# A change to a kernel

A Trainium2 kernel in raw Bass. Each change is traced through the code before it is run; then its result is given, and at the end why.

## The inputs

From the reference program:

~~~python
D_MODEL = 1024
BATCH = 1
SEQ = 256
DEPTH = 1
DEC_BATCH = 8
DEC_SEQ = 16
PAST_LEN = 128
CHUNK = 64
D_MIX = D_MODEL
D_RET = D_MIX // 2
D_CONV = D_MIX - D_RET
N_RET_HEADS = 4
HEAD_DIM = D_RET // N_RET_HEADS
CONV_W = 3
N_EXPERTS = 32
TOP_K = 4
D_FF = D_MODEL
SWIGLU_LIMIT = 7.0
SWIGLU_ALPHA = 1.702
ROPE_BASE = 10000.0
LN_EPS = 1e-5
GN_EPS = 1e-5
MOE_BLOCK = 128
DEEPNORM_ALPHA = (2.0 * DEPTH) ** 0.25
DEEPNORM_BETA = (8.0 * DEPTH) ** -0.25
D_IN_PROJ = 4 * D_RET + 3 * D_CONV
kernel_name = "hybrid_retention_shortconv_moe_step"
_drawn_inputs = setup_inputs
def setup_inputs(seed: int = 0) -> dict:
    key = jax.random.key(seed)
    ks = jax.random.split(key, 24)
    f32 = jnp.float32
    nrm = lambda k, shape, scale: jax.random.normal(k, shape, f32) * scale
    return {
        "x_prompt": nrm(ks[0], (BATCH, SEQ, D_MODEL), 1.0),
        "x_sample": nrm(ks[1], (DEC_BATCH, DEC_SEQ, D_MODEL), 1.0),
        "state_retention": nrm(ks[2], (DEPTH, DEC_BATCH, N_RET_HEADS, HEAD_DIM, HEAD_DIM), 0.3),
        "state_conv": nrm(ks[3], (DEPTH, DEC_BATCH, CONV_W - 1, D_CONV), 1.0),
        "w_in": nrm(ks[4], (DEPTH, D_MODEL, D_IN_PROJ), D_MODEL ** -0.5),
        "beta_ret": 1.0 + nrm(ks[5], (DEPTH, D_RET), 0.02),
        "beta_conv": 1.0 + nrm(ks[6], (DEPTH, D_CONV), 0.02),
        "conv_w": nrm(ks[7], (DEPTH, CONV_W, D_CONV), CONV_W ** -0.5),
        "conv_b": nrm(ks[8], (DEPTH, D_CONV), 0.02),
        "w_out": nrm(ks[9], (DEPTH, D_MIX, D_MODEL), D_MIX ** -0.5 * DEEPNORM_BETA),
        "ln1_g": 1.0 + nrm(ks[10], (DEPTH, D_MODEL), 0.02),
        "ln1_b": nrm(ks[11], (DEPTH, D_MODEL), 0.02),
        "w_router": nrm(ks[12], (DEPTH, D_MODEL, N_EXPERTS), D_MODEL ** -0.5),
        "b_router": nrm(ks[13], (DEPTH, N_EXPERTS), 0.01),
        "w_gu": nrm(ks[14], (DEPTH, N_EXPERTS, D_MODEL, 2 * D_FF), D_MODEL ** -0.5),
        "b_gu": nrm(ks[15], (DEPTH, N_EXPERTS, 2 * D_FF), 0.01),
        "w_down": nrm(ks[16], (DEPTH, N_EXPERTS, D_FF, D_MODEL), D_FF ** -0.5 * DEEPNORM_BETA),
        "b_down": nrm(ks[17], (DEPTH, N_EXPERTS, D_MODEL), 0.01),
        "ln2_g": 1.0 + nrm(ks[18], (DEPTH, D_MODEL), 0.02),
        "ln2_b": nrm(ks[19], (DEPTH, D_MODEL), 0.02),
    }
def setup_inputs(seed=0):
    import zlib
    import numpy as np
    out = dict(_drawn_inputs(seed))
    spreads = {}
    factors = {'beta_ret': 4.618,
     'beta_conv': 3.648,
     'conv_b': 3.727,
     'b_router': 3.477,
     'b_gu': 8.0,
     'b_down': 8.0,
     'ln2_g': 2.895,
     'ln2_b': 2.841}
    for name, (base, spread) in spreads.items():
        noise = np.random.default_rng([zlib.crc32(name.encode()), seed]).standard_normal(out[name].shape)
        drawn = base * np.exp(spread * noise) if base else spread * noise
        out[name] = __import__('jax').numpy.asarray(drawn.astype(out[name].dtype))
    for name, factor in factors.items():
        out[name] = (out[name] * factor).astype(out[name].dtype)
    return out
~~~

## The kernel

This version passes the check below. Parts that the changes do not touch are left out, as marked.

~~~python
import math
from contextlib import ExitStack
import numpy as np
import concourse.bass as bass
from concourse import mybir
F32 = mybir.dt.float32
BF16 = mybir.dt.bfloat16
F32R = mybir.dt.float32r
I32 = mybir.dt.int32
U32 = mybir.dt.uint32
ALU = mybir.AluOpType
ACT = mybir.ActivationFunctionType
AXX = mybir.AxisListType.X
D = 1024
KC = D // 128
SEQ, STREAMS, STEP = 256, 8, 16
PAST = 128
T = SEQ + STREAMS * STEP
NT = T // 128
PT = SEQ // 128
DR = 512
H, HD = 4, 128
DC = 512
CT = DC // 128
# ... lines 25 to 37 left out
RING = 12
WIDE = 16
# ... lines 40 to 51 left out
LATE = tuple(range(WIDE, WIDE + 4))
# ... lines 53 to 91 left out
    same = (p[None, :] // STEP) == (p[:, None] // STEP)
# ... lines 93 to 99 left out
def build(nc, x_tok, x_t, s_ret, conv_in, w_in, w_out, chan, beta_ret, ln1, ln2, w_router, b_router,
          w_gu, b_gu, w_down, b_down, consts, mconsts, dmask, y_out, retp_out, rets_out, conv_out):
    carry = constants()[3]
    es = ExitStack()
    with es:
        def sb(name, shape, dt=F32, ctx=es):
            return ctx.enter_context(nc.sbuf_tensor(name, shape, dt))
        def sem(name):
            return es.enter_context(nc.semaphore(name))
# ... lines 109 to 132 left out
        minus_half = sb("minus_half", [128, H])
        ln1_t = sb("ln1_t", [128, 2, KC])
        ident = cst[:, C_ID:C_ID + 128]
        banks = es.enter_context(nc.psum_tensor("bank", [128, 8, 512], F32))
        bank = [banks[:, i, :] for i in range(8)]
# ... lines 138 to 146 left out
        vv = sb("vv", [128, NT, DR], ctx=mix)
        zu = sb("zu", [128, CT * (ZW + CW)], ctx=mix)
        st0 = sb("st0", [128, H, STREAMS * HD], ctx=mix)
        kk = sb("kk", [128, NT, DR], ctx=mix)
        tmp = sb("tmp", [128, 2, DR], ctx=mix)
# ... lines 152 to 157 left out
        cin = sb("cin", [128, CT, STREAMS, 2], ctx=mix)
        ust = sb("ust", [128, CT, 2 + 2 * STREAMS], ctx=mix)
        gst = sb("gst", [128, NT, H, 6], ctx=mix)
        gmv = sb("gmv", [128, NT, H, 2], ctx=mix)
        gve = sb("gve", [128, NT, H], ctx=mix)
        grs = sb("grs", [128, NT, H], ctx=mix)
# ... lines 164 to 187 left out
        scores = hflat[:, 0:H * 512].rearrange("p (h n) -> p h n", h=H)
        qmask = hflat[:, H * 512:H * 512 + 1024]
# ... lines 190 to 224 left out
        side_again = {j: sem(f"side_again{j}") for j in (LATE[0], LATE[2], LATE[3])}
        piece_used = sem("piece_used")
        first_in = [sem(f"first_in{k}") for k in range(4)]
        xt_in, x_in, cst_in, mcst_in, dm_in, st_in = map(sem, ("xt_in", "x_in", "cst_in", "mcst_in", "dm_in", "st_in"))
        chan_in, bias_in, ln1_in, ln2_in, router_in = map(sem, ("chan_in", "bias_in", "ln1_in", "ln2_in", "router_in"))
        y_stored, retp_stored, conv_stored = map(sem, ("y_stored", "retp_stored", "conv_stored"))
        rets_stored = [sem(f"rets_stored{h}") for h in range(H)]
# ... lines 232 to 234 left out
        bias_split = sem("bias_split")
        x_hi_ready, x_lo_ready, w_hi_ready, w_lo_ready, half_used = map(
            sem, ("x_hi_ready", "x_lo_ready", "w_hi_ready", "w_lo_ready", "half_used"))
        tok_mm, rotated, v_out, g_sig, g_out = map(sem, ("tok_mm", "rotated", "v_out", "g_sig", "g_out"))
        qk_t, qk_t_out = sem("qk_t"), sem("qk_t_out")
        score_mm, score_out = sem("score_mm"), sem("score_out")
        qm_ready, qm_used = sem("qm_ready"), sem("qm_used")
        chan_mm, c_out, u_out, conv_ready = map(sem, ("chan_mm", "c_out", "u_out", "conv_ready"))
        gn_var, gn_rstd, o_free, o_ready_m = map(sem, ("gn_var", "gn_rstd", "o_free", "o_ready_m"))
        kd_ready, stp_mm, stp_out = sem("kd_ready"), sem("stp_mm"), sem("stp_out")
        vm_ready, sts_mm, sts_out = sem("vm_ready"), sem("sts_mm"), sem("sts_out")
        ust_out, tap_ready = sem("ust_out"), sem("tap_ready")
# ... lines 247 to 269 left out
        comb_mm, y_added = sem("comb_mm"), sem("y_added")
        out_ready_v, y_shift, y_scaled, y_gained = map(sem, ("out_ready_v", "y_shift", "y_scaled", "y_gained"))
# ... lines 272 to 277 stand in the diff
        def room(n):
            return ring[:, n, :] if n < RING else old_rooms[:, n - RING, :]
        def out_words(n, c):
            return mixer_room(IN_PIECES + 2 * n + c // 4), slice((c % 4) * 512, (c % 4 + 1) * 512)
# ... lines 282 to 287 left out
        def rooms(n, units):
            r = ring[:, n:n + units, :] if n < RING else old_rooms[:, n - RING:n - RING + units, :]
            return r.rearrange("p a b -> p (a b)")
        mixer_fills = [sum(mixer_room(i) == n for i in range(1, MIX_PIECES)) if n < RING else 0 for n in range(WIDE)]
# ... lines 292 to 303 left out
        runs = [(j, GU_UNITS) for j in range(0, 2 * GU_PIECES, GU_UNITS)] \
# ... lines 305 to 314 left out
        def tok_done(eng, group, t):
            if t < NT - 1:
                eng.wait_ge(tok_mm, (NT - 1) * group + t + 1)
            else:
                eng.wait_ge(piece_used, 2 * (group + 1))
        def chan_done(eng, group, c):
            if c < CT - 1:
                eng.wait_ge(chan_mm, (CT - 1) * (group - 4) + c + 1)
            else:
                eng.wait_ge(piece_used, 2 * (group + 1))
        block = es.enter_context(nc.Block())
        @block.sync
        def _(sp):
# ... lines 328 to 339 left out
            def mixer_piece(i):
                if i >= RING - PARTS:
                    sp.wait_ge(piece_used, i - (RING - PARTS) + 1)
# ... lines 343 to 348 left out
            def load_mixer_tables():
                sp.dma_start(cst[:, :], consts).then_inc(cst_in, 16)
                sp.dma_start(chn[:, :, :], chan).then_inc(chan_in, 16)
                sp.dma_start(btr[:, :], beta_ret).then_inc(chan_in, 16)
                sp.dma_start(cin[:, :, :, :], conv_in).then_inc(chan_in, 16)
                sp.dma_start(dm, dmask).then_inc(dm_in, 16)
            def load_states(*heads):
                for h in heads:
                    sp.dma_start(st0[:, h, :].rearrange("p (b e) -> p b e", b=STREAMS),
                                 s_ret[:, h].rearrange("b d e -> d b e")).then_inc(st_in, 16)
# ... lines 359 to 399 left out
            def aside_pieces(pair, ea, eb):
# ... lines 401 to 405 left out
                for j, units in cycled[:ahead] + aside + cycled[ahead:]:
                    if j == LATE[0]:
                        sp.wait_ge(piece_used, used + LATE[0] + (1 if pair == 1 else 2))
# ... lines 409 to 411 left out
                    elif j == LATE[2]:
                        k = (LATE[2] - LATE[0]) * 256
                        rows = w_down[bass.ds(ea, 1), k:k + 128 * DN_RUN, :].rearrange("e (p k) n -> p e (k n)", p=128)
                        for n, dst in ((0, last_old), (1, in_lnp)):
                            sp.wait_ge(piece_used, used + LATE[n + (1 if pair == 1 else 2)] + 1)
                            sp.dma_start(dst.unsqueeze(1), rows[:, :, n * PW:(n + 1) * PW])\
                                .then_inc(side_again[LATE[n + 2]], 16)
# ... lines 419 to 433 left out
            free = RING - OUT_PIECES
            def first_room(g):
                expert_piece(piece_of[g], 0, 1, room(g % WIDE)).then_inc(slot_full[g % WIDE], 16)
            def first_side(j):
                expert_piece(j, 0, 1, side[j]).then_inc(side_full[j], 16)
            late_rooms = HIGH_ROOMS[0][1:] + HIGH_ROOMS[1]
            for n in range(PARTS, free):
# ... lines 441 to 465 stand in the diff
            sp.wait_ge(h_raw, 2 * NT)
            first_side(LATE[3])
            sp.wait_ge(logit_mm, NT)
            for j in EARLY:
                first_side(j)
            for g in range(WIDE, FIRST_FILLS):
                sp.wait_ge(piece_used, MIX_PIECES + piece_of[g - WIDE] + 1)
                first_room(g)
# ... lines 474 to 498 left out
            sp.wait_ge(conv_stored, 16)
        @block.tensor
        def _(pe):
            def products(i, h, tiles, operands, bank_free=None):
                parts = w_parts[:, (2 * i + h) % PARTS, :, :].rearrange("p s (k n) -> p s k n", n=512)
                for n, (x, w) in enumerate(((x_hi, 0), (x_lo, 0), (x_hi, 1))):
# ... lines 505 to 513 left out
                    for t in range(tiles):
                        if bank_free and n == h == i % 2 == 0:
                            bank_free(t)
                        for k in range(2):
                            c = 4 * (i % 2) + 2 * h + k
                            out, lhs, rhs = operands(t, x[:, c, :], parts[:, w, k, :])
# ... lines 520 to 528 stand in the diff
                            elif h and i % 2:
# ... lines 530 to 538 stand in the diff
            w = room(mixer_room(0)).rearrange("p (k n) -> p k n", n=512)
            for k in range(2):
                pe.wait_ge(first_in[k], 32)
# ... lines 542 to 557 left out
            for n, (src, b) in enumerate(((qo, 0), (qo, 1), (qo, 2), (kk, 7), (kk, 6), (kk, 0))):
                if n == 5:
                    pe.wait_ge(qk_t_out, 1)
                for h in range(H):
                    mm = pe.transpose(bank[b][:, h * 128:(h + 1) * 128],
# ... lines 563 to 623 stand in the diff
                pe.wait_ge(out_hi_ready, c + 1)
                pe.wait_ge(out_lo_ready[0], c + 1)
                for t in range(NT):
                    if c == 0:
                        pe.wait_ge(o_t_out, t + 1)
                    out, x = bank[mix_banks[t][0]][:, :], mixed_hi[:, c, t * 128:(t + 1) * 128]
                    pe.matmul(out, x, out_hi(0, c), start=(c == 0), stop=False)
                    pe.matmul(out, x, out_lo(0, c), start=False, stop=False)
            def out_low(c):
                pe.wait_ge(mixed_lo_ready, c + 1)
                for t in range(NT):
                    mm = pe.matmul(bank[mix_banks[t][0]][:, :], mixed_lo[:, c, t * 128:(t + 1) * 128], out_hi(0, c),
                                   start=False, stop=(c == KC - 1))
                    if c >= KC - 2 and t == NT - 1:
                        mm.then_inc(piece_used, 1)
                    elif c == KC - 1:
                        mm.then_inc(mix_low_mm, 1)
            def wout(t, chunks):
                for c in chunks:
                    x_h, x_l = mixed_hi[:, c, t * 128:(t + 1) * 128], mixed_lo[:, c, t * 128:(t + 1) * 128]
                    out = bank[mix_banks[t][1]][:, :]
                    if t == 0:
                        pe.wait_ge(out_hi_ready, KC + c + 1)
                    pe.matmul(out, x_h, out_hi(1, c), start=(c == 0), stop=False)
                    if t == 0:
                        pe.wait_ge(out_lo_ready[1], c + 1)
                    pe.matmul(out, x_h, out_lo(1, c), start=False, stop=False)
                    mm = pe.matmul(out, x_l, out_hi(1, c), start=False, stop=(c == KC - 1))
                if t == NT - 1:
                    mm.then_inc(piece_used, 1)
                elif c == KC - 1:
                    mm.then_inc(mix_mm, 1)
# ... lines 656 to 687 left out
            def gather_first(t, chunks):
                pe.wait_ge(norm_ready, 2 * t + 2)
                for c in chunks:
                    mm = pe.matmul(bank[6 + c // 4][:, (c % 4) * 128:(c % 4 + 1) * 128],
                                   hid[:, t, c * 128:(c + 1) * 128], onehot[:, t, :],
                                   start=(t == 0 and c % 4 == 0), stop=(t == NT - 1), skip_group_check=True)
                    if t == NT - 1 and c % 4 == 3:
                        mm.then_inc(half_gathered, 1)
            def gate_up_bias(a):
                for n in range(2):
# ... lines 698 to 721 stand in the diff
                wout(t, range(4, KC))
            def keep_busy(columns):
                pe.matmul(bank[1][:, 0:columns], ident, cst[:, 0:columns], start=True, stop=True)
# ... lines 725 to 786 left out
            def gates():
                for t in range(NT):
                    pe.matmul(bank[5][:, T:T + 2], onehot[:, t, :], gate_2[:, t, :], start=(t == 0), stop=(t == NT - 1),
                              skip_group_check=True)
# ... lines 791 to 943 left out
        def _(act):
# ... lines 945 to 947 left out
            def high_parts(*halves):
                for n in halves:
                    i, h = n // 2, n % 2
                    if i:
                        mixer_wait(act, i)
                        if h:
                            act.wait_ge(piece_used, i)
                            act.wait_ge(w_lo_ready, n - 2)
                        elif i > 1:
                            act.wait_ge(half_used, i - 1)
                            act.wait_ge(w_lo_ready, n - 2)
                    w = room(mixer_room(i))[:, h * (PW // 2):(h + 1) * (PW // 2)]
                    act.copy(w_parts[:, n % PARTS, 0, :], w).then_inc(w_hi_ready, 1)
            for k in range(KC):
# ... lines 962 to 965 left out
                act.copy(x_hi[:, k, :], x_landed[:, k, :]).then_inc(x_hi_ready, 1)
# ... lines 967 to 972 left out
            high_parts(14, 15, 16)
            for t in range(NT):
                tok_done(act, 3, t)
                act.copy(vv[:, t, :], bank[3 + t][:, :]).then_inc(v_out, 1)
            for n, (dst, b) in enumerate(((qT, 0), (qT, 1), (qT, 2), (kT, 7), (kT, 6), (kT, 0))):
                act.wait_ge(qk_t, n + 1)
                act.copy(dst[:, :, (n % 3) * 128:(n % 3 + 1) * 128],
                         bank[b][:, :].rearrange("p (h n) -> p h n", h=H)).then_inc(qk_t_out, 1)
                if n == 2:
                    high_parts(17)
            high_parts(18, 19, 20)
# ... lines 984 to 1020 stand in the diff
                act.wait_ge(o_t_out, h + 1)
                act.copy(mixed_hi[:, h, :], qkt[:, h, :]).then_inc(mixed_hi_ready, 1)
            for c in range(CT):
# ... lines 1024 to 1041 stand in the diff
                         bank[act_banks[t][n]][:, :].rearrange("p (k n) -> p k n", k=4)).then_inc(h_t_out, 1)
            for t in range(NT):
                copy_h_t(t, 0)
                copy_h_t(t, 1)
            for t in range(NT):
                act.wait_ge(row_shift, t + 1)
                for n in range(2):
                    o = slice(n * 512, (n + 1) * 512)
# ... lines 1050 to 1059 left out
            def copy_gates(n):
                act.wait_ge(gt_mm, n)
                act.copy(gt[:, :], bank[5][:, 0:T])
                for a in range(2):
                    r = slice(64 * a, 64 * a + 64)
                    act.copy(gate_s[r, :], bank[5][r, T + a:T + a + 1]).then_inc(gt_ready, 1)
# ... lines 1066 to 1072 left out
            def pair(p, first=False, last=False):
                copy_gates(p + 1)
                for a in range(2):
# ... lines 1076 to 1078 left out
                    act.copy(act_t[:, a, :, :].rearrange("p k n -> p (k n)"), bank[5][:, :]).then_inc(act_t_ready, 1)
                    if first and a == 0:
                        act.wait_ge(r_t, 1)
                        act.copy(tr[:, 0, :], bank[6][0:E, 0:T]).then_inc(r_t_out, 1)
                        act.copy(tr[:, 1, :], bank[7][0:E, 0:T]).then_inc(r_t_out, 1)
# ... lines 1084 to 1111 left out
        def _(pool):
            pool.memset(minus_half[:, :], -0.5).then_inc(pool_ready, 1)
            pool.wait_ge(pool_ready, 1)
            def low_parts(*halves):
                for n in halves:
                    i, h = n // 2, n % 2
                    pool.wait_ge(w_hi_ready, n)
                    w = room(mixer_room(i))[:, h * (PW // 2):(h + 1) * (PW // 2)]
                    pool.tensor_tensor(w_parts[:, n % PARTS, 1, :], w, w_parts[:, n % PARTS, 0, :].bitcast(F32),
                                       ALU.subtract).then_inc(w_lo_ready, 1)
            low_parts(*range(1, 8))
# ... lines 1123 to 1133 stand in the diff
            def row_rstd(t):
                pool.wait_ge(ln_var, t + 1)
                n = t % NT
                pool.tensor_tensor(rstd[:, n:n + 1], veps[:, n:n + 1], minus_half[:, 0:1], ALU.pow)\
                    .then_inc(ln_rstd, 1)
            pool.wait_ge(cst_in, 16)
            pool.wait_ge(v_out, NT)
# ... lines 1141 to 1146 stand in the diff
            for n in range(2):
                pool.tensor_tensor(wr_parts[:, :, n, :], wr[:, :, :], ln1_t[:, n, :].unsqueeze(2)
                                   .to_broadcast([128, KC, E]), ALU.mult).then_inc(wr_ready, 1)
# ... lines 1150 to 1153 left out
            for n in range(2):
                pool.wait_ge(y_scaled, n + 1)
                o = slice(n * 512, (n + 1) * 512)
                pool.tensor_tensor(xy[:, 0, o], xy[:, 0, o], lnp[:, 0, o], ALU.mult).then_inc(y_gained, 1)
                row_rstd(NT + 1 + n)
                pool.wait_ge(y_gained, n + 1)
                pool.tensor_tensor(xy[:, 0, o], xy[:, 0, o], lnp[:, 1, o], ALU.add).then_inc(y_pool, 1)
        @block.vector
        def _(dve):
# ... lines 1163 to 1167 left out
            dve.memset(tmp[:, 0, 0:256], 0.0).then_inc(zeros_ready, 1)
# ... lines 1169 to 1192 left out
            for t in range(NT):
                dve.wait_ge(g_sig, t + 1)
                dve.tensor_tensor(gg[:, t, :], gg[:, t, :], bank[t][:, :], ALU.mult).then_inc(g_out, 1)
            dve.wait_ge(bias_in, 96)
            link(dve.tensor_copy(biasp[:, :], bias32))
            for n in (1, 2):
                for m in range(n, 3):
                    r = slice(E * m, E * (m + 1))
                    ins = dve.tensor_tensor(bias32[r, :], bias32[r, :], biasp[r, :], ALU.subtract)
                    link(ins)
                    ins = dve.tensor_copy(biasp[r, :], bias32[r, :])
                    if n < m:
                        link(ins)
# ... lines 1206 to 1212 stand in the diff
            def q_slabs(h):
                flat = qmask[:, h * 256:(h + 1) * 256]
                for_b = bass.AP(tensor=flat.tensor, offset=flat.offset,
                                ap=[list(flat.ap[0]), [64, STREAMS // 2], [32 + STEP, 2], [1, STEP]])
                dve.tensor_tensor(for_b, qT[:, h, SEQ:].rearrange("p (j r i) -> p j r i", r=2, i=STEP),
                                  mcst[:, M_QD + h * STEP:M_QD + (h + 1) * STEP].unsqueeze(1).unsqueeze(1)
                                  .to_broadcast([128, STREAMS // 2, 2, STEP]), ALU.mult).then_inc(qm_ready, 1)
            for h in range(H):
                q_slabs(h)
            def out_low_parts(n, chunks):
                for c in chunks:
                    dve.wait_ge(out_hi_ready, KC * n + c + 1)
# ... lines 1225 to 1247 stand in the diff
                                        kk[:, t, :].rearrange("p (h d) -> p h d", h=H),
# ... lines 1249 to 1254 stand in the diff
                    ins = dve.bn_stats(gst[:, t, h, :], bank[t][:, h * 128:(h + 1) * 128])
                link(ins)
                for h in range(H):
                    ins = dve.bn_aggr(gmv[:, t, h, :], gst[:, t, h, :])
                link(ins)
                dve.tensor_scalar_add(gve[:, t, :], gmv[:, t, :, 1], EPS).then_inc(gn_var, 1)
            for t in range(NT):
                dve.wait_ge(gn_rstd, t + 1)
                for h in range(H):
# ... lines 1264 to 1271 stand in the diff
                    link(ins)
                for c in range(CT):
                    ins = dve.scalar_tensor_tensor(z[:, c, :], u[:, c, tap:tap + ZW], chn[:, c, tap:tap + 1],
                                             z[:, c, :], ALU.mult, ALU.add)
# ... lines 1276 to 1282 stand in the diff
                zs = bass.AP(tensor=zs.tensor, offset=zs.offset,
                             ap=[list(zs.ap[0]), [STEP + 2, STREAMS], [1, STEP]])
# ... lines 1285 to 1300 stand in the diff
                    dve.tensor_tensor(mixed_lo[:, c, :], qkt[:, c, :], mixed_hi[:, c, :].bitcast(F32), ALU.subtract)\
                        .then_inc(mixed_lo_ready, 1)
            def residual(t, n):
                b, o = bank[mix_banks[t][n]], slice(n * 512, (n + 1) * 512)
# ... lines 1305 to 1308 left out
                dve.scalar_tensor_tensor(hid[:, t, o], xy[:, t, o], ALPHA, b[:, :], ALU.mult, ALU.add)\
# ... lines 1310 to 1314 left out
            def logit_offset(t):
# ... lines 1316 to 1319 left out
                dve.scalar_tensor_tensor(lg[:, t, :], wr_sum[:, 0, :], shift[:, t:t + 1], wr_sum[:, 1, :],
                                         ALU.mult, ALU.add).then_inc(row_off, 1)
# ... lines 1322 to 1340 left out
            def choose(t):
                dve.wait_ge(logit_mm, t + 1)
                dve.scalar_tensor_tensor(lg[:, t, :], bank[(5, 6, 5)[t]][:, 0:E], rstd[:, t:t + 1], lg[:, t, :],
                                         ALU.mult, ALU.add).then_inc(lg_out, 1)
                dve.wait_ge(lg_out, t + 1)
                link(dve.max(m8[:, t, :], lg[:, t, :]))
                dve.tensor_scalar(nm1[:, t:t + 1], m8[:, t, 0:1], -1.0, None, ALU.mult).then_inc(nm_ready, 1)
# ... lines 1348 to 1360 left out
            def first_pair_slots(t0, t1):
                dve.wait_ge(rank_mm, t1)
                n = t1 - t0
                link(dve.scalar_tensor_tensor(rank_all[:, t0:t1, 0:E], bank[3][:, t0 * E:t1 * E]
                                              .rearrange("p (t e) -> p t e", t=n), 1.0, msk[:, t0:t1, :],
                                              ALU.add, ALU.mult))
# ... lines 1367 to 1373 left out
                                .to_broadcast([3 * E, 2, SLOTS])).then_inc(sel_ready, 1)
            def down_rows_of(n):
# ... lines 1376 to 1389 stand in the diff
            router_sums()
            for t in range(NT):
# ... lines 1392 to 1409 left out
            for c in range(4, KC):
                dve.tensor_scalar(xg[:, c, :], bank[7][:, (c - 4) * 128:(c - 3) * 128], ln1_t[:, 0, c:c + 1],
                                  ln1_t[:, 1, c:c + 1], ALU.mult, ALU.add).then_inc(first_xg_v, 1)
# ... lines 1413 to 1459 left out
            def low_outputs(p, last=False):
                dve.wait_ge(gt_ready, 2 * p + 2)
                for hf in range(2):
# ... lines 1463 to 1469 left out
                    dve.scalar_tensor_tensor(oo_lo[:, hf, :], oo_raw[:, hf, :], gate_s[:, 0:1],
                                             oo_hi[:, hf, :].bitcast(F32), ALU.mult, ALU.subtract).then_inc(oo_lo_ready, 1)
            def add_outputs(p, first):
                for i in range(2 * NT):
# ... lines 1474 to 1476 left out
                    if first:
                        dve.wait_ge(h_ready, NT)
                        dve.scalar_tensor_tensor(xy[:, t, o], hid[:, t, o], ALPHA, bank[comb_banks[i]][:, :],
                                                 ALU.mult, ALU.add).then_inc(y_added, 1)
# ... lines 1481 to 1483 left out
            def pair(p, first=False, second=False, last=False):
# ... lines 1485 to 1490 left out
                for a in range(2):
# ... lines 1492 to 1502 left out
                    dve.tensor_tensor(act_h[:, a, :], up_c[:, :], sig[:, :], ALU.mult).then_inc(act_ready, 1)
# ... lines 1504 to 1540 left out
            def centre(t):
                for n in range(2):
                    b = bank[last_banks[2 * t + n]]
                    dve.scalar_tensor_tensor(b[:, :], b[:, :], mv[:, t, 0:1], lnp[:, 0, n * 512:(n + 1) * 512],
                                             ALU.subtract, ALU.mult).then_inc(y_centred, 1)
            def finish(t):
                dve.wait_ge(ln_rstd, NT + t + 1)
                for n in range(2):
                    o = slice(n * 512, (n + 1) * 512)
                    dve.wait_ge(y_centred, 2 * (t - 1) + n + 1)
                    dve.scalar_tensor_tensor(xy[:, t, o], bank[last_banks[2 * t + n]][:, :], rstd[:, t:t + 1],
                                             lnp[:, 1, o], ALU.mult, ALU.add).then_inc(y_done, 1)
# ... lines 1553 to 1593 left out
~~~

## The check

Each version is built for the chip and then run in the instruction-level simulator with its race detector on. The run must end, and the outputs must be finite and agree with the reference within bounds. A version can fail by a data race, a semaphore race, a deadlock, NaN or inf, wrong values, a read of memory that it has not written, or a refusal by the build. The simulator fills memory that was never written with NaN and refuses most reads of bytes that still belong to an earlier tile.

## Change 1, to the kernel above

~~~diff
--- before.py
+++ after.py
@@ -272,6 +272,7 @@
         y_pool, y_centred, y_done = map(sem, ("y_pool", "y_centred", "y_done"))
         last_banks = (6, 7, 0, 1, 2, 3)
         down_banks = (4, 5)
+        chan_banks = (4, 5, 7, 6)
         comb_banks = (2, 3, 4, 2, 3, 4)
         def mixer_room(i):
             return PARTS + (i - MIX_PIECES) % (RING - PARTS)
@@ -441,25 +442,24 @@
                 if n not in late_rooms:
                     sp.wait_ge(piece_used, MIX_PIECES - RING + n + 1)
                     first_room(n)
+            for h in range(H - 1):
+                sp.wait_ge(rets_stored[h], 16)
+            first_room(RING + 2)
+            sp.wait_ge(rets_stored[H - 1], 16)
+            sp.wait_ge(retp_stored, 16)
+            first_room(RING + 3)
+            first_side(LATE[1])
             sp.wait_ge(o_t_out, H)
             first_side(LATE[0])
             sp.wait_ge(conv_ready, CT)
             first_room(RING)
-            sp.wait_ge(rets_stored[0], 16)
             first_room(RING + 1)
             sp.wait_ge(piece_used, IN_PIECES + 2)
             for n in HIGH_ROOMS[0][1:] + (free, free + 1):
                 first_room(n)
-            sp.wait_ge(rets_stored[1], 16)
-            sp.wait_ge(rets_stored[2], 16)
-            first_room(RING + 2)
             sp.wait_ge(piece_used, IN_PIECES + 3)
             first_room(HIGH_ROOMS[1][0])
             first_room(free + 2)
-            sp.wait_ge(rets_stored[3], 16)
-            sp.wait_ge(retp_stored, 16)
-            first_room(RING + 3)
-            first_side(LATE[1])
             sp.wait_ge(piece_used, MIX_PIECES)
             first_room(HIGH_ROOMS[1][1])
             first_room(free + 3)
@@ -520,9 +520,11 @@
                             mm = pe.matmul(out, lhs, rhs, start=(n == 0 and c == 0), stop=(n == 2 and c == KC - 1))
                         if n == 2:
                             yield t, mm
-            def proj(group, tiles, done, operands, bank_free=None):
+            def proj(group, tiles, done, operands, bank_free=None, between=None):
                 for i in (2 * group, 2 * group + 1):
                     for h in range(2):
+                        if between and (i % 2, h) in between:
+                            between[i % 2, h]()
                         for t, mm in products(i, h, tiles, operands, bank_free):
                             if t == tiles - 1:
                                 mm.then_inc(piece_used if h else half_used, 1)
@@ -530,9 +532,9 @@
                                 mm.then_inc(done, 1)
             def tok_proj(group, banks):
                 proj(group, NT, tok_mm, lambda t, x, w: (bank[banks[t]][:, :], x[:, t * 128:(t + 1) * 128], w))
-            def chan_proj(group, bank_free=None):
-                proj(group, CT, chan_mm, lambda c, x, w: (bank[3 + c][:, 0:T], w[:, c * 128:(c + 1) * 128], x),
-                     bank_free)
+            def chan_proj(group, bank_free=None, between=None):
+                proj(group, CT, chan_mm, lambda c, x, w: (bank[chan_banks[c]][:, 0:T], w[:, c * 128:(c + 1) * 128], x),
+                     bank_free, between)
             pe.wait_ge(zeros_ready, 1)
             for n in range(4):
                 pe.matmul(bank[7][:, 0:256], tmp[:, 0, 0:128], tmp[:, 0, 0:256], start=True, stop=True)
@@ -563,61 +565,67 @@
                                       src[:, n % 3, h * 128:(h + 1) * 128], ident)
                 mm.then_inc(qk_t, 1)
             def banks_after_v(c):
-                if c < NT:
-                    pe.wait_ge(v_out, c + 1)
+                if c < 2:
+                    pe.wait_ge(v_out, c + 2)
                 else:
-                    pe.wait_ge(qk_t_out, 5)
+                    pe.wait_ge(qk_t_out, c + 2)
             chan_proj(4, banks_after_v)
             pe.wait_ge(qk_t_out, 6)
-            for h, b in enumerate((0, 1, 2, 7)):
+            for h, b in enumerate((0, 1, 2, 3)):
                 pe.matmul(bank[b][:, 0:256], kT[:, h, 0:128], qT[:, h, 0:256], start=True, stop=True)
                 pe.matmul(bank[b][:, 256:384], kT[:, h, 128:256], qT[:, h, 128:256], start=True, stop=True)
                 pe.matmul(bank[b][:, 384:512], kT[:, h, 256:384], qT[:, h, 256:384], start=True, stop=True)\
                     .then_inc(score_mm, 1)
+            def retention():
+                pe.wait_ge(score_out, H)
+                pe.wait_ge(st_in, 16 * H)
+                for h in range(H):
+                    o = slice(h * 128, (h + 1) * 128)
+                    s = scores[:, h, :]
+                    pe.matmul(bank[0][:, o], s[:, 0:128], vv[:, 0, o], start=True, stop=True)
+                    pe.matmul(bank[1][:, o], s[:, 128:256], vv[:, 0, o], start=True, stop=False)
+                    pe.matmul(bank[1][:, o], s[:, 256:384], vv[:, 1, o], start=False, stop=True)
+                    pe.matmul(bank[2][:, o], s[:, 384:512], vv[:, 2, o], start=True, stop=False, skip_group_check=True)
+                    pe.wait_ge(qm_ready, h + 1)
+                    for r in range(2):
+                        for j in range(4):
+                            b = 2 * j + r
+                            mm = pe.matmul(bank[2][32 * j:32 * j + 32, o],
+                                           qmask[:, (8 * h + b) * 32:(8 * h + b + 1) * 32],
+                                           st0[:, h, b * HD:(b + 1) * HD], start=False, stop=(r == 1),
+                                           skip_group_check=True)
+                    mm.then_inc(qm_used, 1)
+                pe.wait_ge(kd_ready, 1)
+                for h in range(H):
+                    o = slice(h * 128, (h + 1) * 128)
+                    pe.matmul(bank[3][:, o], kk[:, 0, o], vv[:, 0, o], start=True, stop=False)
+                    mm = pe.matmul(bank[3][:, o], kk[:, 1, o], vv[:, 1, o], start=False, stop=True)
+                mm.then_inc(stp_mm, 1)
+            def streams(h):
+                for q in range(4):
+                    r = slice(32 * q, 32 * q + 32)
+                    mm = pe.matmul(bank[q][:, (h % 2) * 256:(h % 2 + 1) * 256], kk[r, 2, h * 128:(h + 1) * 128],
+                                   tmp[r, :, h * 128:(h + 1) * 128], start=True, stop=True, skip_group_check=True)
+                mm.then_inc(sts_mm, 1)
+            def first_streams():
+                pe.wait_ge(vm_ready, 2)
+                pe.wait_ge(o_free, NT)
+                pe.wait_ge(stp_out, 1)
+                streams(0)
+                streams(1)
             pe.wait_ge(c_out, CT)
-            chan_proj(5)
-            pe.wait_ge(score_out, H)
-            pe.wait_ge(st_in, 16 * H)
-            for h in range(H):
-                o = slice(h * 128, (h + 1) * 128)
-                s = scores[:, h, :]
-                mm = pe.matmul(bank[0][:, o], s[:, 0:128], vv[:, 0, o], start=True, stop=True)
-                pe.matmul(bank[1][:, o], s[:, 128:256], vv[:, 0, o], start=True, stop=False)
-                pe.matmul(bank[1][:, o], s[:, 256:384], vv[:, 1, o], start=False, stop=True)
-                pe.matmul(bank[2][:, o], s[:, 384:512], vv[:, 2, o], start=True, stop=False, skip_group_check=True)
-                pe.wait_ge(qm_ready, h + 1)
-                for r in range(2):
-                    for j in range(4):
-                        b = 2 * j + r
-                        mm = pe.matmul(bank[2][32 * j:32 * j + 32, o], qmask[:, (8 * h + b) * 32:(8 * h + b + 1) * 32],
-                                       st0[:, h, b * HD:(b + 1) * HD], start=False, stop=(r == 1),
-                                       skip_group_check=True)
-                mm.then_inc(qm_used, 1)
-            pe.wait_ge(kd_ready, 1)
-            for h in range(H):
-                o = slice(h * 128, (h + 1) * 128)
-                pe.matmul(bank[7][:, o], kk[:, 0, o], vv[:, 0, o], start=True, stop=False)
-                mm = pe.matmul(bank[7][:, o], kk[:, 1, o], vv[:, 1, o], start=False, stop=True)
-            mm.then_inc(stp_mm, 1)
-            pe.wait_ge(u_out, CT)
-            chan_proj(6)
+            chan_proj(5, None, {(0, 1): retention, (1, 1): first_streams})
+            pe.wait_ge(sts_out, 2)
+            streams(2)
+            streams(3)
+            chan_proj(6, lambda c: pe.wait_ge(u_out, c + 1))
             pe.wait_ge(o_ready_m, NT)
-            pe.wait_ge(stp_out, 1)
-            for h, b in enumerate((0, 7, 2, 1)):
+            pe.wait_ge(sts_out, H)
+            for h, b in enumerate((0, 3, 2, 1)):
                 for t in range(NT):
                     mm = pe.transpose(bank[b][:, t * 128:(t + 1) * 128], qo[:, t, h * 128:(h + 1) * 128], ident)
                 mm.then_inc(o_t, 1)
-            def streams(h):
-                if h == 0:
-                    pe.wait_ge(vm_ready, 2)
-                else:
-                    pe.wait_ge(sts_out, h)
-                for q in range(4):
-                    r = slice(32 * q, 32 * q + 32)
-                    mm = pe.matmul(bank[3 + q][:, (h % 2) * 256:(h % 2 + 1) * 256], kk[r, 2, h * 128:(h + 1) * 128],
-                                   tmp[r, :, h * 128:(h + 1) * 128], start=True, stop=True, skip_group_check=True)
-                mm.then_inc(sts_mm, 1)
-            mix_banks = ((0, 1), (7, 3), (2, 4))
+            mix_banks = ((0, 1), (3, 7), (2, 4))
             tr_banks = (0, 1)
             def out_high(c):
                 pe.wait_ge(mixed_hi_ready, c + 1)
@@ -698,24 +706,11 @@
                     for hf in range(2):
                         pe.matmul(bank[2 * a + n][64 * hf:64 * hf + 64, :], sel[:, a, :],
                                   biasp[:, n * FF + hf * 512:n * FF + (hf + 1) * 512], start=True, stop=False)
-            for c in range(H):
+            for c in range(KC):
                 out_high(c)
-            pe.wait_ge(conv_ready, CT)
-            streams(0)
-            for c in range(H, H + 2):
-                out_high(c)
-            streams(1)
-            for c in range(H + 2, KC):
-                out_high(c)
-            streams(2)
-            for c in range(H):
+            for c in range(KC):
                 out_low(c)
-            streams(3)
-            for c in range(H, KC):
-                out_low(c)
-            wout(0, range(4))
-            pe.wait_ge(sts_out, H)
-            for t in range(1, NT):
+            for t in range(NT):
                 wout(t, range(4))
             router_sums()
             for t in range(NT):
@@ -984,37 +979,47 @@
             act.wait_ge(bias_split, 1)
             for c in range(CT):
                 chan_done(act, 4, c)
-                act.copy(z[:, c, 0:T], bank[3 + c][:, 0:T]).then_inc(c_out, 1)
+                act.copy(z[:, c, 0:T], bank[chan_banks[c]][:, 0:T]).then_inc(c_out, 1)
             def out_high_parts(n, chunks):
                 for c in chunks:
                     if c % 4 == 0:
                         mixer_wait(act, IN_PIECES + 2 * n + c // 4)
                     r, o = out_words(n, c)
                     act.copy(out_hi(n, c), room(r)[:, o]).then_inc(out_hi_ready, 1)
+            def store_states(*heads):
+                for h in heads:
+                    act.wait_ge(sts_out, h + 1)
+                    act.dma_start(rets_out[:, h].rearrange("b d e -> d b e"),
+                                  st0[:, h, :].rearrange("p (b e) -> p b e", b=STREAMS)).then_inc(rets_stored[h], 16)
             high_parts(21)
             act.wait_ge(score_out, H)
             out_high_parts(0, range(4))
-            high_parts(22, 23, 24, 25)
+            high_parts(22)
             act.wait_ge(stp_mm, 1)
             act.wait_ge(qk_t_out, 6)
-            act.copy(kk[:, 0, :], bank[7][:, :]).then_inc(stp_out, 1)
+            act.copy(kk[:, 0, :], bank[3][:, :]).then_inc(stp_out, 1)
             act.wait_ge(stp_out, 1)
             act.dma_start(retp_out.rearrange("h d e -> d h e"), kk[:, 0, :].rearrange("p (h e) -> p h e", h=H))\
                 .then_inc(retp_stored, 16)
-            act.wait_ge(ust_out, 2)
-            act.dma_start(conv_out, ust[:, :, :]).then_inc(conv_stored, 16)
+            high_parts(23, 24)
+            store_states(0, 1)
+            high_parts(25)
             act.wait_ge(u_out, CT)
             act.wait_ge(chan_in, 48)
             for c in range(CT):
                 act.activation(z[:, c, :], u[:, c, 0:ZW], ACT.Identity, scale=chn[:, c, 0:1], bias=chn[:, c, 3:4])\
                     .then_inc(tap_ready, 1)
-            high_parts(26, 27)
+            store_states(2, 3)
+            high_parts(26)
+            act.wait_ge(ust_out, 2)
+            act.dma_start(conv_out, ust[:, :, :]).then_inc(conv_stored, 16)
+            high_parts(27)
             act.wait_ge(piece_used, IN_PIECES - 1)
             out_high_parts(0, range(4, KC))
             act.wait_ge(piece_used, IN_PIECES)
             act.dma_start(xy[:, :, :], x_tok.rearrange("(t p) n -> p t n", p=128)).then_inc(x_in, 16)
             act.wait_ge(chan_in, 48)
-            for h, b in enumerate((0, 7, 2, 1)):
+            for h, b in enumerate((0, 3, 2, 1)):
                 act.wait_ge(o_t, h + 1)
                 act.activation(qkt[:, h, :], bank[b][:, 0:T], ACT.Copy, scale=btr[:, h:h + 1])\
                     .then_inc(o_t_out, 1)
@@ -1024,18 +1029,10 @@
                 act.wait_ge(conv_ready, c + 1)
                 act.copy(mixed_hi[:, H + c, :], qkt[:, H + c, :]).then_inc(mixed_hi_ready, 1)
             out_high_parts(1, range(KC))
-            def store_states(h):
-                act.wait_ge(sts_out, h + 1)
-                act.dma_start(rets_out[:, h].rearrange("b d e -> d b e"),
-                              st0[:, h, :].rearrange("p (b e) -> p b e", b=STREAMS)).then_inc(rets_stored[h], 16)
-            store_states(0)
-            store_states(1)
-            store_states(2)
-            store_states(3)
             act.wait_ge(piece_used, IN_PIECES + 2)
             for n in range(2):
                 act.dma_start(lnp[:, n, :], ln1[n:n + 1, :].to_broadcast([128, D])).then_inc(ln1_in, 16)
-            act_banks = ((0, 1), (7, 3), (2, 4))
+            act_banks = ((0, 1), (3, 7), (2, 4))
             def copy_h_t(t, n):
                 act.wait_ge(h_t, 2 * t + n + 1)
                 act.copy(xt[:, 4 * n:4 * n + 4, t * 128:(t + 1) * 128],
@@ -1123,11 +1120,7 @@
             pool.wait_ge(x_lo_ready, KC)
             pool.wait_ge(piece_used, 1)
             pool.memset(qmask, 0.0).then_inc(pool_ready, 1)
-            low_parts(*range(8, 26))
-            for t in range(NT):
-                pool.wait_ge(gn_var, t + 1)
-                pool.tensor_tensor(grs[:, t, :], gve[:, t, :], minus_half[:, 0:H], ALU.pow).then_inc(gn_rstd, 1)
-            low_parts(26, 27)
+            low_parts(*range(8, 23))
             def v_streams(i):
                 pool.tensor_tensor(tmp[:, i, :], vv[:, 2, :], cst[:, C_BM + i:C_BM + i + 1].to_broadcast([128, DR]),
                                    ALU.mult).then_inc(vm_ready, 1)
@@ -1141,6 +1134,10 @@
             pool.wait_ge(rotated, 2 * NT)
             for i in range(2):
                 v_streams(i)
+            for t in range(NT):
+                pool.wait_ge(gn_var, t + 1)
+                pool.tensor_tensor(grs[:, t, :], gve[:, t, :], minus_half[:, 0:H], ALU.pow).then_inc(gn_rstd, 1)
+            low_parts(*range(23, 28))
             pool.wait_ge(router_in, 32)
             pool.wait_ge(ln1_t_in, 32)
             pool.wait_ge(o_ready_m, NT)
@@ -1206,7 +1203,7 @@
             ins.then_inc(bias_split, 1)
             dve.wait_ge(dm_in, 16)
             dve.wait_ge(pool_ready, 2)
-            for h, b in enumerate((0, 1, 2, 7)):
+            for h, b in enumerate((0, 1, 2, 3)):
                 dve.wait_ge(score_mm, h + 1)
                 dve.tensor_tensor(scores[:, h, :], bank[b][:, :], dm[:, h * 512:(h + 1) * 512], ALU.mult)\
                     .then_inc(score_out, 1)
@@ -1225,23 +1222,6 @@
                     r, o = out_words(n, c)
                     dve.tensor_tensor(out_lo(n, c), room(r)[:, o], out_hi(n, c).bitcast(F32), ALU.subtract)\
                         .then_inc(out_lo_ready[n], 1)
-            out_low_parts(0, range(4))
-            dve.wait_ge(chan_in, 48)
-            dve.wait_ge(bias_split, 1)
-            sview = u[:, :, SEQ + 2:].rearrange("p c (b i) -> p c b i", b=STREAMS)
-            dve.memset(u[:, :, 0:2], 0.0)
-            dve.tensor_copy(sview[:, :, :, 0:2], cin[:, :, :, :])
-            for c in range(CT):
-                chan_done(dve, 5, c)
-                b = bank[3 + c]
-                dve.tensor_tensor(u[:, c, 2:SEQ + 2], b[:, 0:SEQ], z[:, c, 0:SEQ], ALU.mult)
-                dve.tensor_tensor(sview[:, c, :, 2:], b[:, SEQ:T].rearrange("p (b i) -> p b i", b=STREAMS),
-                                  z[:, c, SEQ:T].rearrange("p (b i) -> p b i", b=STREAMS), ALU.mult)\
-                    .then_inc(u_out, 1)
-            dve.wait_ge(u_out, CT)
-            dve.tensor_copy(ust[:, :, 0:2], u[:, :, SEQ:SEQ + 2]).then_inc(ust_out, 1)
-            dve.tensor_copy(ust[:, :, 2:].rearrange("p c (b r) -> p c b r", r=2), sview[:, :, :, STEP:])\
-                .then_inc(ust_out, 1)
             dve.wait_ge(qk_t_out, 6)
             for t in range(NT):
                 ins = dve.tensor_tensor(kk[:, t, :].rearrange("p (h d) -> p h d", h=H),
@@ -1249,6 +1229,12 @@
                                         mcst[:, M_KD + t * H:M_KD + (t + 1) * H].unsqueeze(2)
                                         .to_broadcast([128, H, HD]), ALU.mult)
             ins.then_inc(kd_ready, 1)
+            out_low_parts(0, range(4))
+            dve.wait_ge(chan_in, 48)
+            dve.wait_ge(bias_split, 1)
+            sview = u[:, :, SEQ + 2:].rearrange("p c (b i) -> p c b i", b=STREAMS)
+            dve.memset(u[:, :, 0:2], 0.0)
+            dve.tensor_copy(sview[:, :, :, 0:2], cin[:, :, :, :])
             dve.wait_ge(qm_used, H)
             for t in range(NT):
                 for h in range(H):
@@ -1264,8 +1250,32 @@
                     ins = dve.tensor_scalar(qo[:, t, h * 128:(h + 1) * 128], bank[t][:, h * 128:(h + 1) * 128],
                                             gmv[:, t, h, 0:1], grs[:, t, h:h + 1], ALU.subtract, ALU.mult)
                 ins.then_inc(o_free, 1)
+            def gate_rows(t):
                 dve.wait_ge(o_free, t + 1)
                 dve.tensor_tensor(qo[:, t, :], qo[:, t, :], gg[:, t, :], ALU.mult).then_inc(o_ready_m, 1)
+            def new_states(h):
+                dve.wait_ge(sts_mm, h - h % 2 + 2)
+                own = st0[:, h, :].rearrange("p (q n) -> p q n", q=4)
+                dve.scalar_tensor_tensor(own, own, float(carry[h]), banks[:, 0:4, (h % 2) * 256:(h % 2 + 1) * 256],
+                                         ALU.mult, ALU.add).then_inc(sts_out, 1)
+            gate_rows(0)
+            new_states(0)
+            new_states(1)
+            for c in range(CT):
+                chan_done(dve, 5, c)
+                b = bank[chan_banks[c]]
+                dve.tensor_tensor(u[:, c, 2:SEQ + 2], b[:, 0:SEQ], z[:, c, 0:SEQ], ALU.mult)
+                dve.tensor_tensor(sview[:, c, :, 2:], b[:, SEQ:T].rearrange("p (b i) -> p b i", b=STREAMS),
+                                  z[:, c, SEQ:T].rearrange("p (b i) -> p b i", b=STREAMS), ALU.mult)\
+                    .then_inc(u_out, 1)
+            new_states(2)
+            new_states(3)
+            gate_rows(1)
+            gate_rows(2)
+            dve.wait_ge(u_out, CT)
+            dve.tensor_copy(ust[:, :, 0:2], u[:, :, SEQ:SEQ + 2]).then_inc(ust_out, 1)
+            dve.tensor_copy(ust[:, :, 2:].rearrange("p c (b r) -> p c b r", r=2), sview[:, :, :, STEP:])\
+                .then_inc(ust_out, 1)
             dve.wait_ge(tap_ready, CT)
             for tap in (1, 2):
                 if tap > 1:
@@ -1276,7 +1286,7 @@
             link(ins)
             for c in range(CT):
                 chan_done(dve, 6, c)
-                b = bank[3 + c]
+                b = bank[chan_banks[c]]
                 dve.scalar_tensor_tensor(qkt[:, H + c, 0:SEQ], b[:, 0:SEQ], chn[:, c, 4:5], z[:, c, 0:SEQ],
                                          ALU.mult, ALU.mult)
                 zs = z[:, c, SEQ + 2:SEQ + 2 + (STREAMS - 1) * (STEP + 2) + STEP]
@@ -1285,16 +1295,10 @@
                 dve.scalar_tensor_tensor(qkt[:, H + c, SEQ:T].rearrange("p (b i) -> p b i", b=STREAMS),
                                          b[:, SEQ:T].rearrange("p (b i) -> p b i", b=STREAMS), chn[:, c, 4:5],
                                          zs, ALU.mult, ALU.mult).then_inc(conv_ready, 1)
-            dve.wait_ge(st_in, 16 * H)
-            def new_states(h):
-                dve.wait_ge(sts_mm, h + 1)
-                own = st0[:, h, :].rearrange("p (q n) -> p q n", q=4)
-                dve.scalar_tensor_tensor(own, own, float(carry[h]), banks[:, 3:7, (h % 2) * 256:(h % 2 + 1) * 256],
-                                         ALU.mult, ALU.add).then_inc(sts_out, 1)
             def row_stats(t, count):
                 link(dve.bn_aggr(mv[:, t, :], stat[:, t, :, :].rearrange("p a b -> p (a b)")))
                 dve.tensor_scalar_add(veps[:, t:t + 1], mv[:, t, 1:2], EPS).then_inc(ln_var, 1)
-            mix_banks = ((0, 1), (7, 3), (2, 4))
+            mix_banks = ((0, 1), (3, 7), (2, 4))
             def mixed_low(*chunks):
                 for c in chunks:
                     dve.wait_ge(mixed_hi_ready, c + 1)
@@ -1376,14 +1380,8 @@
                 dve.tensor_copy(sel_down[:, :, :], sel_all[:, bass.ds(2 * n, 2)].unsqueeze(2)
                                 .to_broadcast([3 * E, 2, SLOTS])).then_inc(sel_down_ready, 1)
             out_low_parts(0, range(4, KC))
-            new_states(0)
-            mixed_low(*range(H))
-            new_states(1)
-            mixed_low(*range(H, KC))
-            new_states(2)
-            out_low_parts(1, range(3))
-            new_states(3)
-            out_low_parts(1, range(3, KC))
+            mixed_low(*range(KC))
+            out_low_parts(1, range(KC))
             dve.wait_ge(x_in, 16)
             dve.wait_ge(router_in, 32)
             link(dve.memset(ones, 1.0))
~~~

### Trace

1. Hunks in order.
   - `chan_banks = (4, 5, 7, 6)` replaces `3 + c`.
   - SP: rooms `RING + 2`, `RING + 3` and `first_side(LATE[1])` move ahead of the `o_t_out` wait.
   - `proj`/`chan_proj` gain `between`.
   - PE: scores use banks 0, 1, 2, 3. `retention` and `first_streams` run inside group 5, streams write banks 0 to 3, transposes use 0, 3, 2, 1, and `mix_banks[1]` becomes (3, 7). The stream calls leave the output projection.
   - ACT: copy banks, `store_states` earlier, `high_parts` split, `conv_out` later.
   - Pool: `low_parts` is split around `v_streams` and `gn_rstd`.
   - DVE: `kd_ready` earlier, group norm before `u`, `gate_rows` split off, `new_states` on banks 0 to 3, its `st_in` wait removed.

2. `chan_banks` against earlier owners. V copies read `bank[3 + t]`, so banks 3, 4, 5. `banks_after_v`: c=0 (bank 4) waits `v_out` 2, c=1 (bank 5) waits 3, c=2 (bank 7) waits `qk_t_out` 4, c=3 (bank 6) waits 5. In the ACT list (0, 1, 2, 7, 6, 0) bank 7 is the fourth copy and 6 the fifth. The counts match. Scores in bank 3 need `v_out` 1, which the PE has passed; bank 0 needs `qk_t_out` 6, which is waited for.

3. Do the `between` calls deadlock? Group 5 has pieces 10 and 11, halves 20 to 23. `retention` runs before half 21 and `first_streams` before half 23. `retention` waits on `score_out` 4, `st_in` 64, `qm_ready` and `kd_ready`. DVE issues scores, `q_slabs` and then `kk` scaling before `out_low_parts`, and `kd_ready` needs only `qk_t_out` 6, so nothing there depends on a later PE step. The SP lines issuing `load_states` are partly left out. A mixer piece waits at most for `piece_used` 17 - 10 + 1 = 8, while 10 pieces are used here, so the mixer waits cannot hold the loads back.

4. ACT and Pool during group 5. ACT does 21 (`piece_used` 10), `score_out`, four `out_hi` chunks, 22 (`half_used` 10, met by half 20 of piece 10, as piece 0 adds no half count), then `stp_mm`. Pool ends its first run at half 22, for which `w_hi_ready` 22 suffices, then sets `vm_ready` 2 and serves `gn_var`. `first_streams` wants `vm_ready` 2, `o_free` 3 and `stp_out` 1. DVE reaches `o_free` from `qm_used` 4 and `gn_rstd`, having passed `out_low_parts(0, range(4))`, whose `out_hi_ready` 4 ACT gave before half 22. No cycle.

5. Later halves. ACT 23 needs `piece_used` 11 and `w_lo_ready` 21; 24 needs `half_used` 11 and `w_lo_ready` 22. Both are met before half 23. `store_states(0, 1)` then waits for `sts_out` 2, which follows `first_streams`. Pool's 23 comes after `gn_rstd` 3, and half 23 runs. ACT 25 wants `piece_used` 12, then `u_out` 4 from DVE. PE streams 2 and 3 need `sts_out` 2, and group 6 waits `u_out` c + 1 per bank. ACT 26 needs `half_used` 12 and 27 `piece_used` 13. `ust_out` sits between them, and DVE reaches it after `sts_mm` 4 without any ACT step past 25. It finishes.

6. Banks 0 to 3 in `retention` and streams. `score_out` 4 frees 0 to 3 before the first retention write. DVE reads 0 to 2 after `qm_used` 4, while PE is on bank 3 or 4 to 7. ACT reads bank 3 after `stp_mm`. Streams overwrite 0 to 2 after `o_free` 3 and bank 3 after `stp_out`.
   In `streams`, row tile q writes only `bank[q]`. The Trainium skill's PSUM page says different row tiles may not write one bank at once; here each has its own. A later `start=True` in the bank clears bits of a finished group only, data untouched.

7. `new_states(h)` waits `h - h % 2 + 2`: 2, 2, 4, 4. So both column halves are written before DVE reads either, which matters since the PSUM page makes a collision per bank and quadrant, not per column. PE's streams 2 and 3 wait `sts_out` 2, after both reads. The transposes wait `sts_out` 4. The removed DVE `st_in` wait: PE waited `st_in` 64 before the matmuls that lead to `sts_mm`, so the DMA is ordered before the DVE read and write of `st0` through that chain.

8. Are `u`, `z` and `qo` intact? `gate_rows(t)` waits `o_free` t + 1, so `qo` is visible to the same engine. `ust` copies wait `u_out` 4. ACT overwrites `z` only after `u_out` 4, when DVE has read it. Group 6 writes `chan_banks[c]` after `u_out` c + 1, set by the second of the two reads. In the last half each bank's increment comes on its last matmul.

9. Output projection banks. Transposes h = 0..3 go to 0, 3, 2, 1 and ACT reads the same tuple. `out_high(0)` waits `o_t_out` t + 1 for banks 0, 3, 2: counts 1, 2, 3 free exactly those. `wout` uses 1, 7, 4 after `mixed_hi_ready` 8, which follows `o_t_out` 4 and `conv_ready` 4, so DVE has read 4 and 7. Banks 5 and 6 are freed by the same `conv_ready`, replacing the dropped `sts_out` wait. `act_banks` and both `mix_banks` tuples agree. The `h_t` transposes are in left-out lines, so their naming is not visible.

10. SP reuse of rooms. Rooms 14 and 15 alias mixer memory. The old waits name `rets_stored[0]` for room 13, 1 and 2 for 14, 3 and `retp_stored` for 15 and `LATE[1]`. The new order asks 0 to 2 for room 14 and 3 plus `retp_stored` for 15. `st0` is followed by `kk` and `tmp`; the last readers of `kk[:, 2, :]` and `tmp` are streams 2 and 3, and `sts_out` 4 precedes `rets_stored[3]`.
    Question: does `LATE[1]` reach `qo` or `gg`, still in use by `gate_rows(1)` after `sts_out` 4? It used to follow `o_t_out`. Its address is in left-out lines, so the printed text shows no overlap. The old placement beside `retp_stored`, with `LATE[0]` the one behind `o_t_out`, fits `kk` and `tmp`. Rooms 12 and 13 keep `conv_ready`, and `rets_stored[0]` is still waited for earlier. This stays a residual risk.

11. Earlier `v_streams` writes to `tmp`: it still waits `rotated` 6 and `v_out` 3, and `streams` reads `tmp` only after `vm_ready` 2. `conv_out` waits `ust_out` 2 still. These close.

12. Weighing: waits form no cycle, every bank transfer has a count that fits, and semaphores keep one incrementing engine or DMA each. The riskiest new access is streams into banks 0 to 3, closed by `pe.wait_ge(o_free, NT)` with `stp_out`. The one opening is the unseen address behind `first_side(LATE[1])`, where a failure would be a data race. The forecast is a pass.

Verdict before the run: it passes the check (chance of passing: 72 in 100).

### Result

The version passed the check. It also gave the right result on a Trainium2 chip.

## Why change 1 passed

A near version failed with a data race:

~~~text
PsumBankConflict: PSUM bank conflict (core 0): PE WRITE(bank) and the earlier PE WRITE(bank) both use PSUM bank 0, partitions 0-31, and nothing orders them: the earlier instruction is PE instruction #541 and engine PE is only synchronized with PE instructions through #484. PSUM collision: two Tensor Engine matmuls from different row tiles (stationary operands at SBUF partitions 0 and 32, tiling mode 32x128) write the same PSUM bank quadrant (partitions 0-127 and 0-127) without ordering. The PE array runs different row tiles of one tiling mode concurrently; on trn2 this is NRT error 1004 (PSUM_COLLISION) at 4 or more fp32 columns per matmul and silently wrong sums at 1-2 columns.
[cut]
~~~

From that version to this one (the hunks that bear on the fault; 11 others are left out):

~~~diff
--- before.py
+++ after.py
@@ -598,34 +599,32 @@
                 for h in range(H):
                     o = slice(h * 128, (h + 1) * 128)
-                    pe.matmul(bank[7][:, o], kk[:, 0, o], vv[:, 0, o], start=True, stop=False)
-                    mm = pe.matmul(bank[7][:, o], kk[:, 1, o], vv[:, 1, o], start=False, stop=True)
+                    pe.matmul(bank[3][:, o], kk[:, 0, o], vv[:, 0, o], start=True, stop=False)
+                    mm = pe.matmul(bank[3][:, o], kk[:, 1, o], vv[:, 1, o], start=False, stop=True)
                 mm.then_inc(stp_mm, 1)
             def streams(h):
                 for q in range(4):
                     r = slice(32 * q, 32 * q + 32)
-                    b = (0, 1, 2, 7)[2 * (h % 2) + q // 2]
-                    mm = pe.matmul(bank[b][:, (q % 2) * 256:(q % 2 + 1) * 256], kk[r, 2, h * 128:(h + 1) * 128],
+                    mm = pe.matmul(bank[q][:, (h % 2) * 256:(h % 2 + 1) * 256], kk[r, 2, h * 128:(h + 1) * 128],
                                    tmp[r, :, h * 128:(h + 1) * 128], start=True, stop=True, skip_group_check=True)
                 mm.then_inc(sts_mm, 1)
             def first_streams():
                 pe.wait_ge(vm_ready, 2)
-                pe.wait_ge(o_free, 2)
-                streams(0)
                 pe.wait_ge(o_free, NT)
                 pe.wait_ge(stp_out, 1)
+                streams(0)
                 streams(1)
             pe.wait_ge(c_out, CT)
             chan_proj(5, None, {(0, 1): retention, (1, 1): first_streams})
-            for h in (2, 3):
-                pe.wait_ge(sts_out, h - 1)
-                streams(h)
+            pe.wait_ge(sts_out, 2)
+            streams(2)
+            streams(3)
             chan_proj(6, lambda c: pe.wait_ge(u_out, c + 1))
             pe.wait_ge(o_ready_m, NT)
             pe.wait_ge(sts_out, H)
-            for h, b in enumerate((0, 7, 2, 1)):
+            for h, b in enumerate((0, 3, 2, 1)):
                 for t in range(NT):
                     mm = pe.transpose(bank[b][:, t * 128:(t + 1) * 128], qo[:, t, h * 128:(h + 1) * 128], ident)
                 mm.then_inc(o_t, 1)
-            mix_banks = ((0, 1), (7, 3), (2, 4))
+            mix_banks = ((0, 1), (3, 7), (2, 4))
             tr_banks = (0, 1)
             def out_high(c):
@@ -1256,8 +1255,8 @@
                 dve.tensor_tensor(qo[:, t, :], qo[:, t, :], gg[:, t, :], ALU.mult).then_inc(o_ready_m, 1)
             def new_states(h):
-                dve.wait_ge(sts_mm, h + 1)
-                own = st0[:, h, :].rearrange("p (b n) -> p b n", b=2)
-                new = banks[:, 2:8:5, :] if h % 2 else banks[:, 0:2, :]
-                dve.scalar_tensor_tensor(own, own, float(carry[h]), new, ALU.mult, ALU.add).then_inc(sts_out, 1)
+                dve.wait_ge(sts_mm, h - h % 2 + 2)
+                own = st0[:, h, :].rearrange("p (q n) -> p q n", q=4)
+                dve.scalar_tensor_tensor(own, own, float(carry[h]), banks[:, 0:4, (h % 2) * 256:(h % 2 + 1) * 256],
+                                         ALU.mult, ALU.add).then_inc(sts_out, 1)
             gate_rows(0)
             new_states(0)
~~~

The easiest place to break is `streams`. It runs four matmuls whose stationary operands are `kk[r, 2, ...]` with `r = slice(32 * q, 32 * q + 32)`, so they are four different row tiles, and no wait stands between them. The line that keeps it right is `bank[q][:, (h % 2) * 256:(h % 2 + 1) * 256]`: row tile q writes only bank q, for every head. Heads 0 and 1 share a bank, but only through the same row tile.

The near version chose `b = (0, 1, 2, 7)[2 * (h % 2) + q // 2]`. For h = 0 that sends q = 0 and q = 1 to bank 0, at disjoint column halves. The message names PE writes to bank 0 with stationary operands at partitions 0 and 32; the pair is likely those two matmuls of `streams(0)`.

The rule stands in the message and on the PSUM page: two TensorE writes from different row tiles of one tiling mode into one bank and quadrant need ordering. Disjoint columns do not help.

The kernel before the change already kept one bank per row tile, with `bank[3 + q]`. Here `new_states` follows the layout: it waits for `sts_mm` 2 or 4 and reads `banks[:, 0:4, ...]`. `streams(2)` overwrites only after `sts_out` 2.

No chip run of the near version is shown; the page reports error 1004 or wrong sums for such writes.

The trace in hindsight. Step 6 decided it: "row tile q writes only `bank[q]`", tied to the row-tile rule.

Step 12, "closed by `pe.wait_ge(o_free, NT)` with `stp_out`": these waits order other engines' reads of banks 0 to 3, but the near version also had both before `streams(1)`. They do not separate row tiles; `bank[q]` does.

Step 12, "one incrementing engine or DMA each": false for `chan_in`, which three transfers raise to 48. This is harmless.

Step 10 rested on left-out addresses for `LATE[1]`, and step 4's "piece 0 adds no half count" on left-out lines. The pass shows no conflict in either place under the checker.

To carry over. When matmuls whose stationary operands start at different 32-partition rows are moved to new PSUM banks, list the bank for each row tile: two row tiles of one tiling mode with nothing ordering them must not share a bank and quadrant, even at disjoint columns. Waits on other engines whose chain does not include the earlier matmul, like `o_free` and `stp_out` here, do not order them.
